# A change to a kernel

A Trainium2 kernel in raw Bass. Each change is traced through the code before it is run; then its result is given, and at the end why.

## The inputs

From the reference program:

~~~python
D_MODEL = 1024
BATCH = 1
SEQ = 1024
DEPTH = 1
DEC_BATCH = 8
DEC_SEQ = 4
PAST_LEN = 1024
PAGE_SIZE = 128
D_MIX = D_MODEL
D_A = D_MIX // 2
A_GROUPS = 8
A_GDIM = D_A // A_GROUPS
CHUNK = 128
D_B = D_MIX - D_A
NSA_HEADS = 8
HEAD_DIM = D_B // NSA_HEADS
NSA_KV_HEADS = 2
HPG = NSA_HEADS // NSA_KV_HEADS
KV_DIM = NSA_KV_HEADS * HEAD_DIM
CMP_LEN = 32
CMP_STRIDE = 16
CMP_HID = 2 * HEAD_DIM
SEL_BLOCK = 64
SEL_TOP = 16
WINDOW = 512
QBLOCK = 128
REL_BUCKETS = 32
REL_MAX_DIST = 128
MEM_LEN = 256
XA_HEADS = 4
XA_HEAD_DIM = D_MODEL // XA_HEADS
D_FF = 2816
CONV_W = 3
D_IN = 2 * D_A + D_B + 6 * KV_DIM + 3 * NSA_HEADS
NORM_EPS = 1e-6
NEG_INF = -1e30
FORCE_BONUS = 1e4
kernel_name = 'nsa_gmlp_hybrid_step'
~~~

## The kernel

This version passes the check below. Parts that the changes do not touch are left out, as marked.

~~~python
import math
from contextlib import ExitStack
import numpy as np
import concourse.bass as bass
from concourse import mybir
F32 = mybir.dt.float32
F32R = mybir.dt.float32r
I32 = mybir.dt.int32
ALU = mybir.AluOpType
ACT = mybir.ActivationFunctionType
AX = mybir.AxisListType
P = 128
D = 1024
KD = D // P
SEQ = 1024
NS, TS = 8, 4
T = SEQ + NS * TS
# ... lines 18 to 20 left out
DA = 512
AG, AGD = 8, 64
H, HKV, HPG, HD = 8, 2, 4, 64
KV = HKV * HD
# ... lines 25 to 37 left out
TMW = 2 * DA + 2 * KV + 3 * H
VECS, VECW = 2048, 768
# ... lines 40 to 46 stand in the diff
O_TMP = O_VT + TILES * 2 * KV
O_CP = O_TMP + 2 * D
TOP = O_CP + 63 + 128 + 504 + 1024 + 1
def rows_of(t):
    return P if t < TILES - 1 else SROWS
class Chain:
    def __init__(self, eng, sem):
        self.eng, self.sem, self.n = eng, sem, 0
    def __call__(self, ins):
        self.n += 1
        ins.then_inc(self.sem, 1)
        self.eng.wait_ge(self.sem, self.n)
PIECES = [(0, FREE3), (FREE3, 2 * FREE3), (2 * FREE3, T)]
class FeatureNorm:
    def __init__(self, nc, K, tag, x, gain, pieces, sq, root, bank, adds=3, chunks=KD):
        S = K.sem
        self.chunks, self.halves = chunks, chunks // 4
        self.nc, self.K, self.x, self.gain, self.pieces, self.sq, self.r, self.bank, self.adds = \
            nc, K, x, gain, pieces, sq, root, bank, adds
        self.squared, self.summed, self.total, self.std = (S(f"{tag}_{n}") for n in ("squares", "sums", "total", "std"))
        self.rstd, self.scaled, self.linked = (S(f"{tag}_{n}") for n in ("rstd", "scaled", "dve"))
    def square(self, act, p, h):
        a, b = self.pieces[p]
        if h == 0 and p >= len(self.sq):
            act.wait_ge(self.total, p + 1 - len(self.sq))
        self.nc.scalar.activation(self.sq[p % len(self.sq)][:, 4 * h:4 * h + 4, 0:b - a], self.x[:, 4 * h:4 * h + 4, a:b],
                                  ACT.Square).then_inc(self.squared, 1)
    def add_up(self, dve, p):
        a, b = self.pieces[p]
        sq = self.sq[p % len(self.sq)]
        dve.wait_ge(self.squared, self.halves * (p + 1))
        for i in range(self.adds):
            w = self.chunks >> (i + 1)
            if i:
                dve.wait_ge(self.linked, (self.adds - 1) * p + i)
            add = self.nc.vector.tensor_tensor(sq[:, 0:w, 0:b - a], sq[:, 0:w, 0:b - a], sq[:, w:2 * w, 0:b - a], ALU.add)
            add.then_inc(self.linked if i + 1 < self.adds else self.summed, 1)
    def spread(self, pe, p):
        a, b = self.pieces[p]
        pe.wait_ge(self.summed if self.adds else self.squared, p + 1 if self.adds else self.halves * (p + 1))
        if p:
            pe.wait_ge(self.std, p)
        n = self.chunks >> self.adds
        for c in range(n):
            last = self.nc.tensor.matmul(self.bank[:, 0:b - a], self.K.ones[:, :], self.sq[p % len(self.sq)][:, c, 0:b - a],
                                         start=c == 0, stop=c == n - 1)
        last.then_inc(self.total, 1)
    def root(self, act, p, free=None):
        a, b = self.pieces[p]
        act.wait_ge(self.total, p + 1)
        if p >= len(self.r):
            act.wait_ge(*(free or (self.scaled, p - 1)))
        self.nc.scalar.activation(self.r[p % len(self.r)][:, 0:b - a], self.bank[:, 0:b - a], ACT.Sqrt, bias=self.K.eps[:, 0:1],
                                  scale=1.0 / (P * self.chunks)).then_inc(self.std, 1)
    def invert(self, dve, p):
        a, b = self.pieces[p]
        r = self.r[p % len(self.r)][:, 0:b - a]
        dve.wait_ge(self.std, p + 1)
        self.nc.vector.reciprocal(r, r).then_inc(self.rstd, 1)
        dve.wait_ge(self.rstd, p + 1)
    def scale(self, dve, p, dst):
# ... lines 108 to 113 left out
def gather(sp, K, half, name, first=0, count=NS // 2):
# ... lines 115 to 128 left out
def gating_operands(K, I):
    tmp = K.top[:, O_TMP:O_TMP + 2 * D]
    cp = K.top[:, O_CP:TOP]
    ws = tmp[:, 2 * DA:].rearrange("p (g t) -> p g t", g=AG)
# ... lines 133 to 137 left out
def mixer_parts(nc):
    WR = TMW - 2 * DA
    with ExitStack() as mem:
        sb = lambda name, shape, side="left": mem.enter_context(nc.sbuf_tensor(name, shape, F32R, side=side))
# ... lines 142 to 145 left out
        low, high = sb("mix_x_low", [P, KD, T], "right"), sb("mix_x_high", [P, KD, T], "right")
# ... lines 147 to 151 left out
    return high, low, wv, wr, early, late
def output_parts(nc):
    with ExitStack() as mem:
        sb = lambda name, shape: mem.enter_context(nc.sbuf_tensor(name, shape, F32R))
# ... lines 156 to 162 stand in the diff
    WR = TMW - 2 * DA
    CHUNKS = 4 + KD
    L = VECS + VECW
    high, low, wv, wr, early, late = K.mix_parts
    rstd = K.big[:, O_HT + 2 * KD * T:O_HT + 2 * KD * T + T]
    x, m, fm, vt = K.x_all, K.top[:, O_M:O_FM], K.top[:, O_FM:O_VT], K.top[:, O_VT:O_TMP]
# ... lines 169 to 172 left out
    sq = [m[:, v_at + 1536:v_at + 1536 + KD * 384].rearrange("p (c n) -> p c n", c=KD)]
    oh, vec = fm[:BUCKETS + 1, 0:L], fm[:H, L:2 * L]
    lng, lnb = tmp[:, 0:DA], tmp[:, DA:2 * DA]
    ws = tmp[:, 2 * DA:].rearrange("p (g t) -> p g t", g=AG)
# ... lines 177 to 192 left out
    f_high, f_low, done, taken, u_made = S("fm_w_high"), S("fm_w_low"), S("fm_product"), S("fm_taken"), S("u_made")
    oh_came, product, rows, stored = S("bias_came"), S("bias_product"), S("bias_rows"), S("bias_dram")
    cuts = [(a, min(a + 512, L)) for a in range(0, L, 512)]
    def landing(i):
# ... lines 197 to 204 left out
    with nc.Block() as block:
        @block.sync
        def _(sp):
            def weights(i):
                if i in (2, 3, 4, 5) or i >= 8:
                    sp.wait_ge(f_low, i - 1)
                sp.dma_start(landing(i), I["w_fm"][i]).then_inc(f_came[i % 2 + (2 if i >= 6 else 0)], 16)
# ... lines 212 to 277 left out
        def _(pe):
# ... lines 279 to 309 left out
            def bias(b):
# ... lines 311 to 366 left out
        def _(act):
# ... lines 368 to 372 left out
            def weights(i):
                act.wait_ge(f_came[i % 2 + (2 if i >= 6 else 0)], 16 * ((i if i < 6 else i - 6) // 2 + 1))
                nc.scalar.activation(part(i, 0), landing(i), ACT.Copy).then_inc(f_high, 1)
# ... lines 376 to 559 left out
    for to, of in [(w2[v], I["w_cmp2"][v]) for v in range(2)] + [(pe_t[v], I["pe_cmp"][v]) for v in range(2)] + \
                  [(b1, I["b_cmp1"]), (b2k, I["b2k"]), (b2v, I["b2v"].to_broadcast([P, P]))]:
        sp.dma_start(to, of).then_inc(K.cmp_came, 16)
def compress_phase(nc, K, I):
    S = K.sem
# ... lines 565 to 572 left out
    first, hidden, second, out, biased = S("cmp_first"), S("cmp_hidden"), S("cmp_second"), S("cmp_out"), S("cmp_bias")
    pe_w1, summed, vch = S("cmp_pe_product"), S("cmp_pe_sums"), S("cmp_dve")
    terms = ar[:, 16384:18432].rearrange("p (q h) -> p q h", h=P)
    c = K.x_tail
    ones, sums = c[:, 168:169], [c[:, 320 + P * v:320 + P * (v + 1)] for v in range(2)]
# ... lines 578 to 708 left out
    for to, of in [(K.big[:, O_HT + 12288:O_HT + 12288 + I["oh_s"].shape[1]], I["oh_s"]), (dq, I["dq"]), (gm, I["gmat"]),
                   (mn, I["mask_new"]), (mw, I["mask_win"]), (ovl[:NCMP], I["overlap"]), (jj, I["jidx"])] + \
                  [(t4[32 * q:32 * q + 32, :], I["rel_bias"]) for q in range(4)]:
        sp.dma_start(to, of).then_inc(K.sample_came, 16)
    for half in range(2):
# ... lines 714 to 716 left out
def sample_attention(nc, K, I):
    S = K.sem
# ... lines 719 to 735 left out
    pready, turned, ptaken, pv, otaken = S("sa_probs"), S("sa_turned"), S("sa_pt"), S("sa_pv"), S("sa_o")
# ... lines 737 to 741 left out
    with nc.Block() as block:
# ... lines 743 to 753 left out
        def _(pe):
# ... lines 755 to 760 left out
            def score(half):
# ... lines 762 to 765 left out
                for kind in range(6):
                    for n in range(4):
                        s = 4 * half + n
                        bank, a, keys = ((2, 64, K.KCS[:, s, :]), (2, 0, K.FM[:, 6, SEQ:T]), (2, 32, K.FM[:, 7, SEQ:T]),
# ... lines 770 to 924 left out
def prompt_attention(nc, K, I):
    S = K.sem
    ar = K.big[:, O_HT:BIG]
    first = K.first_strips
# ... lines 929 to 938 left out
    turned, copied, pv, o_taken = S("pa_turned"), S("pa_turned_taken"), S("pa_pv"), S("pa_o_taken")
# ... lines 940 to 954 left out
    with nc.Block() as block:
# ... lines 956 to 1029 left out
        def _(dve):
            def add(out, scores, bias, least):
# ... lines 1032 to 1039 left out
            def close(n, g):
# ... lines 1041 to 1043 left out
                top = 992 + P * i
# ... lines 1045 to 1077 left out
        def _(act):
# ... lines 1079 to 1097 left out
            def out(n):
                j, i = STEPS[n]
                act.wait_ge(pv, n + 1)
                nc.scalar.activation(K.BT[:, j, i * P:(i + 1) * P], K.bank[7][:, (n % 4) * P:(n % 4 + 1) * P], ACT.Copy).then_inc(o_taken, 1)
# ... lines 1102 to 1110 left out
                    exp(m, 1)
def mix_output(nc, K, I, O, mkt, mv, qx):
# ... lines 1113 to 1119 stand in the diff
    acc = K.top[:, O_VT + 4 * D:O_VT + 4 * D + T]
    x_sq = [FM[:, 4 * T + T * u:4 * T + T * (u + 1)] for u in range(2)]
    spare = K.big[:, O_HT + 2 * KD * T:BIG]
    r_tok = spare[:, 704:712]
    mem_r = K.memory_std
    gated = FeatureNorm(nc, K, "gated", K.U, K.gains[:, 1, 0:4], PIECES,
# ... lines 1126 to 1135 left out
    w_came, w_split, w_made = [S(f"out_w{u}") for u in range(2)], S("out_w_high"), S("out_w_low")
    ht_high, ht_low = S("out_in_high"), S("out_in_low")
    wo_done, added, x_high, x_low = S("wo_product"), S("wo_added"), S("xq_in_high"), S("xq_in_low")
    squared, summed, total, std, inverted = S("xa_squares"), S("xa_sums"), S("xa_total"), S("xa_std"), S("xa_inverted")
    q_done, q_taken = S("xq_product"), S("xq_taken")
    BANKS = [(0, 1, 6), (7, 2, 3)]
# ... lines 1142 to 1152 left out
    with nc.Block() as block:
# ... lines 1154 to 1173 left out
        def _(act):
            def weights(n):
                act.wait_ge(w_came[n % 2], 16 * (n // 2 + 1))
                if n == 1:
                    act.wait_ge(mem_done, 14)
                if n >= 2:
                    freed(act, n - 2)
                nc.scalar.activation(w_high[:, n % 2], landing[n % 2], ACT.Copy).then_inc(w_split, 1)
# ... lines 1182 to 1206 left out
            for j in range(4):
                h, t = j // 2, j % 2
                nc.scalar.activation(mv[:, t, h * 512:(h + 1) * 512], K.bank[2 + j][:, :], ACT.Copy,
                                     scale=r_tok[:, 4 * t:4 * t + 1]).then_inc(mv_taken, 1)
# ... lines 1211 to 1288 left out
        def _(pe):
# ... lines 1290 to 1300 left out
            def terms(n, k, x, high, low):
                a, b = PIECES[x]
                ws = slice(k * P, (k + 1) * P)
                for m, (wt, h) in enumerate(((w_high, high), (w_high, low), (w_low, high))):
                    last = nc.tensor.matmul(K.bank[BANKS[n % 2][x]][:, 0:b - a], wt[:, n % 2, ws], h[:, a:b],
                                            start=k + m == 0, stop=k == KD - 1 and m == 2)
                return last
# ... lines 1308 to 1343 left out
            def spread(p):
                a, b = PIECES[p]
                pe.wait_ge(summed, KD - 1)
                if p == 2:
                    pe.wait_ge(std, 1)
                nc.tensor.matmul(K.bank[4 + p % 2][:, 0:b - a], K.ones[:, :], acc[:, a:b], start=True, stop=True).then_inc(total, 1)
# ... lines 1350 to 1361 left out
            for n in range(KD + 1, N):
                pe.wait_ge(w_made, n + 1)
                for x in range(3):
# ... lines 1365 to 1368 left out
                    if n == KD + 1 and x == 0:
                        spread(2)
class CrossSample:
    def __init__(self, K):
        S = K.sem
# ... lines 1374 to 1382 stand in the diff
        self.tmp = big[:, O_HT + 2 * KD * T:O_HT + 2 * KD * T + 1544]
        assert O_FM + 12288 + 2048 <= TOP
        self.k_came, self.v_came = ([S(f"xs_{x}{n}") for n in range(NS)] for x in "kv")
        self.zeroed, self.q_ready = S("xs_zeroed"), S("xs_q")
    def load_keys(self, sp, I, n):
        sp.dma_start(self.kr[n], I["mem_kt"][n]).then_inc(self.k_came[n], 16)
    def load_values(self, sp, I, n):
        sp.dma_start(self.vr[n], I["mem_v"][n].rearrange("(m p) n -> p m n", p=P)).then_inc(self.v_came[n], 16)
def cross_prompt(nc, K, I, qx, mkt, mv, sample):
    S = K.sem
# ... lines 1393 to 1398 left out
    turned, taken, pv, o_taken, vch = S("xp_turned"), S("xp_turned_taken"), S("xp_pv"), S("xp_o_taken"), S("xp_dve")
    with nc.Block() as block:
# ... lines 1401 to 1407 left out
        def _(pool):
            nc.gpsimd.memset(sample.qbd, 0.0).then_inc(sample.zeroed, 1)
# ... lines 1410 to 1451 left out
        def _(dve):
# ... lines 1453 to 1469 left out
            dve.wait_ge(sample.zeroed, 1)
            for c in range(KD):
                nc.vector.tensor_copy(sample.qbd[:, c, :, 4 * (c // 2):4 * (c // 2) + 4],
                                      qx[:, c, SEQ:T].rearrange("p (n q) -> p n q", n=NS)).then_inc(sample.q_ready, 1)
            for t in range(n):
                for b in range(2):
                    dve.wait_ge(turned, 2 * t + b + 1)
                    if t >= 2:
                        dve.wait_ge(pv, 2 * (t - 1))
# ... lines 1479 to 1485 left out
        def _(act):
# ... lines 1487 to 1495 left out
            def out(t):
                for b in range(2):
                    act.wait_ge(pv, 2 * t + b + 1)
                    nc.scalar.activation(K.HT[:, 4 * b:4 * b + 4, t * P:(t + 1) * P],
                                         K.bank[6 + b][:, :].rearrange("p (c n) -> p c n", c=4), ACT.Copy).then_inc(o_taken, 1)
            exp(0)
            exp(1)
            for t in range(n):
                if t:
                    out(t - 1)
# ... lines 1506 to 1558 stand in the diff
                last.then_inc(o_turned, 1)
# ... lines 1560 to 1565 stand in the diff
                nc.vector.tensor_scalar(st[:, 1:2], st[:, 0:1], -(XHD ** -0.5), None, ALU.mult).then_inc(neg, 1)
                dve.wait_ge(exps, half + 1)
                link(nc.vector.reciprocal(st[:, 3:4], st[:, 2:3]))
# ... lines 1569 to 1576 stand in the diff
                    last = nc.vector.tensor_copy(K.HT[:, c, SEQ + 16 * half:SEQ + 16 * half + 16].rearrange("p (n q) -> p n q", n=4), src)
                link(last)
        @block.scalar
        def _(act):
            for half in range(2):
                act.wait_ge(neg, half + 1)
                if half:
# ... lines 1584 to 1593 stand in the diff
    landing = sb("ff_weights", [P, 2, D])
    sq = sb("ff_squares", [P, KD, FREE3])
    w_high = sb("ff_weights_high", [P, 2, D], F32R)
    w_low = sb("ff_weights_low", [P, 2, D], F32R, side="right")
    a_high, a_low = sb("ff_act_high", [P, SLOTS, T], F32R, side="right"), sb("ff_act_low", [P, SLOTS, T], F32R, side="right")
    d_landing = sb("ff_down", [P, D], side="right")
    d_high, d_low = sb("ff_down_high", [P, 2, D], F32R, side="right"), sb("ff_down_low", [P, 2, D], F32R, side="right")
    ext, ct = sb("ff_row", [P, 1074], side="right")[:, :], sb("ff_conv", [P, T], side="right")[:, :]
    cpt = sb("ff_small", [P, 848], side="right")
    root = [K.x_tail[:, 256:608], K.x_tail[:, 608:960], sb("ff_root", [P, FREE3], side="right")[:, :]]
    prev = cpt[:, 0:FC * 16].rearrange("p (c n) -> p c n", c=FC)
    co = cpt[:, 352:352 + FC * 18].rearrange("p (c n) -> p c n", c=FC)
    cwb = cpt[:, 752:752 + FC * 4].rearrange("p (c n) -> p c n", c=FC)
# ... lines 1607 to 1614 stand in the diff
    conv_done, gelu_done, vch = S("ff_conv_done"), S("ff_gelu"), S("ff_dve")
    act_made, act_split, act_low = S("ff_act"), S("ff_act_high_made"), S("ff_act_low_made")
    d_came, d_split, d_low_made = S("ff_down_came"), S("ff_down_high_made"), S("ff_down_low_made")
    down_done, down_taken = S("ff_down_product"), S("ff_down_taken")
    norm = FeatureNorm(nc, K, "fin", K.XT, K.gains[:, 5, :], ENDS, [sq], root[:2], K.bank[5])
    end_sq, end_sum = S("fin_end_squares"), S("fin_end_sums")
    E = len(ENDS) - 1
    PRODUCTS = 3 * KD
# ... lines 1623 to 1625 left out
    def down_place(c):
        if c >= FC - 2:
            return w_high[:, c % 2, :], w_low[:, c % 2, :]
        return d_high[:, c % 2, :], d_low[:, c % 2, :]
    parts = [(p, c, c + (4 if p < E else 2)) for p in range(E + 1) for c in range(0, KD, 4 if p < E else 2)]
# ... lines 1631 to 1637 stand in the diff
            sp.dma_start(cwb, I["conv_wb"]).then_inc(small, 16)
            sp.dma_start(d_landing[:, :], I["w_down"][0]).then_inc(d_came, 16)
# ... lines 1640 to 1646 stand in the diff
                        if d < FC:
                            sp.wait_ge(d_low_made, d)
                            sp.dma_start(d_landing[:, :], I["w_down"][d]).then_inc(d_came, 16)
            sp.wait_ge(conv_done, FC)
            sp.dma_start(O["conv"], co).then_inc(K.out_sem, 16)
            for n, (p, c, e) in enumerate(parts):
                a, b = ENDS[p]
                sp.wait_ge(norm.scaled, n + 1)
                sp.dma_start(O["y"][:, c:e, a:b], K.XT[:, c:e, a:b]).then_inc(K.out_sem, 16)
            sp.wait_ge(K.out_sem, 16 * K.outs(1 + len(parts)))
# ... lines 1657 to 1663 stand in the diff
                h, l = down_place(c)
                nc.gpsimd.tensor_tensor(l, d_landing[:, :], h, ALU.subtract).then_inc(d_low_made, 1)
            def activation(c):
                pool.wait_ge(act_split, c + 1)
                nc.gpsimd.tensor_tensor(a_low[:, c % SLOTS], ct, a_high[:, c % SLOTS], ALU.subtract).then_inc(act_low, 1)
            weights(0, 0)
# ... lines 1670 to 1681 left out
        def _(pe):
            def products(c, s, x):
                a, b = PIECES[x]
                for k in range(KD):
                    ws = slice(k * P, (k + 1) * P)
                    for n, (wt, h) in enumerate(((w_high, high), (w_high, low), (w_low, high))):
                        last = nc.tensor.matmul(K.bank[3 * s + x][:, 0:b - a], wt[:, s, ws], h[:, k, a:b],
                                                start=k + n == 0, stop=k == KD - 1 and n == 2)
# ... lines 1690 to 1696 stand in the diff
                    last.then_inc(done, 1)
            def down_part(bank, p, o, chunks, first, end):
                a, b = p
                at = slice(o * P, (o + 1) * P)
                for e, c in enumerate(chunks):
# ... lines 1702 to 1706 left out
            def down(g):
                pe.wait_ge(act_low, 2 * g + 2)
                pe.wait_ge(d_low_made, 2 * g + 2)
                for p in range(3):
                    for o in range(KD):
# ... lines 1712 to 1714 left out
                        down_part(K.bank[6 + n % 2], PIECES[p], o, (2 * g, 2 * g + 1), True, True).then_inc(down_done, 1)
            def last_down():
# ... lines 1717 to 1726 left out
                for p in range(len(ENDS)):
                    for o in range(KD):
# ... lines 1729 to 1733 left out
                        if p and o == 3:
                            norm.spread(pe, p - 1)
                pe.wait_ge(norm.std, E)
                pe.wait_ge(end_sum, 2)
                a, b = ENDS[E]
                for n, c in enumerate((0, 4, 5, 6, 7)):
                    if c:
# ... lines 1741 to 1772 stand in the diff
                down(g)
                up_and_gate(2 * g + 3)
            up_and_gate(FC - 2)
            up_and_gate(FC - 1)
            last_down()
# ... lines 1778 to 1799 stand in the diff
                    weights(0, c + 1)
                if c % 2 and c < FC - 1:
# ... lines 1802 to 1810 left out
                act.wait_ge(gate_done, c + 1)
# ... lines 1812 to 1816 left out
                nc.scalar.activation(a_high[:, c % SLOTS], ct, ACT.Copy).then_inc(act_split, 1)
# ... lines 1818 to 1823 left out
            act.wait_ge(norm.total, E)
            for c in range(KD):
                act.wait_ge(down_taken, LAST + KD * E + c + 1)
                nc.scalar.activation(sq[:, c, 0:b - a], K.XT[:, c, a:b], ACT.Square).then_inc(end_sq, 1)
            norm.root(act, E, (norm.scaled, 2 * (E - 1)))
        @block.vector
        def _(dve):
            count = [0]
            def link(ins):
# ... lines 1833 to 1842 stand in the diff
                nc.vector.tensor_copy(es[:, :, 0:2], prev[:, c, :].rearrange("p (n q) -> p n q", q=2))
                dve.wait_ge(up_done, c + 1)
                n = SEQ - 2 * FREE3
                nc.vector.tensor_tensor(ext[:, 2:2 + FREE3], K.bank[0][:, 0:FREE3], root[0], ALU.mult)
                nc.vector.tensor_tensor(ext[:, 2 + FREE3:2 + 2 * FREE3], K.bank[1][:, 0:FREE3], root[1], ALU.mult)
                nc.vector.tensor_tensor(ext[:, 2 + 2 * FREE3:2 + SEQ], K.bank[2][:, 0:n], root[2][:, 0:n], ALU.mult)
                nc.vector.tensor_tensor(es[:, :, 2:6], K.bank[2][:, n:FREE3].rearrange("p (n q) -> p n q", n=NS),
                                        root[2][:, n:FREE3].rearrange("p (n q) -> p n q", n=NS), ALU.mult).then_inc(up_taken, 1)
# ... lines 1851 to 1860 left out
                nc.vector.scalar_tensor_tensor(cs, es[:, :, 2:6], wt[2], cs, ALU.mult, ALU.add).then_inc(conv_done, 1)
            def gate(c):
# ... lines 1863 to 1866 left out
                dve.wait_ge(gate_done, c + 1)
# ... lines 1868 to 1870 left out
            def add(g):
                for p, (a, b) in enumerate(PIECES):
                    for o in range(KD):
                        n = g * TILE + p * KD + o
                        dve.wait_ge(down_done, n + 1)
                        if g and n % TILE == 0:
# ... lines 1877 to 1898 stand in the diff
                conv(c)
                gate(c)
            for g in range(PAIRS - 2):
                conv(2 * g + 2)
                add(g)
# ... lines 1904 to 1918 left out
            for p, (a, b) in enumerate(ENDS):
                for o in range(KD):
                    n = p * KD + o
                    dve.wait_ge(down_done, LAST + n + 1)
                    nc.vector.tensor_tensor(K.XT[:, o, a:b], K.bank[n % 4][:, 0:b - a], K.XT[:, o, a:b], ALU.add).then_inc(down_taken, 1)
# ... lines 1924 to 1927 left out
                    if p == E and o in (5, 6):
# ... lines 1929 to 1933 left out
                        nc.vector.tensor_tensor(sq[:, 0:w, 0:b - a], sq[:, 0:w, 0:b - a], sq[:, w:2 * w, 0:b - a],
                                                ALU.add).then_inc(end_sum, 1)
# ... lines 1936 to 1940 left out
def program(nc, I, O):
    ctx = ExitStack()
    with ctx:
        K = Places()
        K.n_out, K.page_regs = 0, None
        first_part, K.sems = ExitStack(), []
# ... lines 1947 to 1949 left out
        K.sem = phase_sem
        sb = lambda name, shape, dt=F32: ctx.enter_context(nc.sbuf_tensor(name, shape, dt))
        K.ident = sb("ident", [P, P])
        K.ones = sb("ones", [P, P])
        K.gains = sb("gains", [P, 6, KD])
        K.GT = sb("gates_by_token", [P, TILES, 3 * H])
        K.GS = sb("gates_by_head", [P, H, TILES - 1, 3])
        K.stat = sb("stat", [P, 3, 3 * TILES])
        K.eps = sb("eps", [P, 1])
        K.rtok = K.stat[:, 0, 2 * TILES:3 * TILES]
        K.table = sb("table", [BUCKETS + 1, H])
        K.page_table = sb("pages", [1, NS * NPAGE], I32)
        K.n_pool = I["pool_sel"].shape[0]
        x_place, big_place, top_place = ExitStack(), ExitStack(), ExitStack()
        K.mix_parts = mixer_parts(nc)
        K.out_parts = output_parts(nc)
        x = x_place.enter_context(nc.sbuf_tensor("x", [P, TILES * D], F32, side="right"))
        K.big = big_place.enter_context(nc.sbuf_tensor("big", [P, BIG], F32, side="right"))
        K.top = top_place.enter_context(nc.sbuf_tensor("top", [P, TOP], F32))
        K.ps = ctx.enter_context(nc.psum_tensor("ps", [P, 8 * 512], F32))
        K.bank = [K.ps[:, 512 * b:512 * (b + 1)] for b in range(8)]
        K.XT = x[:, 0:KD * T].rearrange("p (c n) -> p c n", c=KD)
        K.HT = K.big[:, O_HT:O_W].rearrange("p (k n) -> p k n", k=KD)
        K.x_all = x
        K.U = K.top[:, O_M:O_M + 4 * T].rearrange("p (c n) -> p c n", c=4)
        K.V = K.top[:, O_M + TILES * DA:O_FM].rearrange("p (t n) -> p t n", t=TILES)
        K.BT = K.top[:, O_M + TILES * DA:O_M + TILES * DA + 4 * T].rearrange("p (c n) -> p c n", c=4)
        K.FM = K.top[:, O_FM:O_VT].rearrange("p (c n) -> p c n", c=8)
        K.VT = K.top[:, O_VT:O_TMP].rearrange("p (t n) -> p t n", t=TILES)
        cp = K.top[:, O_CP:TOP]
        K.KCP, K.VCP = cp[:, 0:63], cp[:, 64:192]
        K.KCS = cp[:, 192:696].rearrange("p (n c) -> p n c", n=NS)
        K.VCS = cp[:, 696:1720].rearrange("p (n c) -> p n c", n=NS)
        K.vec_dram = nc.dram_tensor("bias_rows", [H, VECS + VECW], F32).ap()
        K.gates_dram = nc.dram_tensor("sample_gates", [SROWS, 3 * H], F32).ap()
        K.out_sem, K.gates_sem, K.wtm_sem, K.gating_sem, K.x_came = (
            ctx.enter_context(nc.semaphore(name)) for name in
            ("outputs_written", "gates_in_dram", "token_major_weights", "gating_operands", "x_came_again"))
        K.slots = [a.rearrange("p (v n) -> p v n", v=2) for a in (x[:, 0:8192], K.big[:, O_HT:O_HT + 8192])]
        K.slots_came = [K.sem(f"pages_half{i}") for i in range(2)]
# ... lines 1990 to 1992 left out
        K.sample_small = (e[:, 0:128], e[:, 128:256], e[:, 256:384].rearrange("p (h n) -> p h n", h=2), e[:, 384:401],
                          e[:, 402:406], e[:, 408:416], e[:, 416:422].rearrange("p (h b) -> p h b", h=2), e[:, 424:438])
        K.cmp_small = ([c[:, 64 * v:64 * (v + 1)] for v in range(2)], [c[:, 128 + 16 * v:144 + 16 * v] for v in range(2)],
                       c[:, 160:162], c[:, 162:163], c[:, 192:320], c[:, 164:166])
        K.cmp_came = K.sem("compress_operands")
        K.cmp_w1 = [a.rearrange("p (q h) -> p q h", h=P) for a in (t, K.big[:, O_HT + 10240:O_HT + 12288])]
        K.cmp_w1_came = [K.sem(f"cmp_w{v}_came") for v in range(2)]
        K.sample_came = K.sem("sample_operands")
        K.sample_o = K.big[:, BIG - 256:BIG].rearrange("p (h n) -> p h n", h=2)
        K.memory = K.top[:, O_FM + 4 * T:O_FM + 4 * T + KD * MEM].rearrange("p (c n) -> p c n", c=KD)
        K.memory_std = x[:, KD * T:KD * T + MEM]
        K.mem_first, K.mem_first_came = K.big[:, BIG - D:BIG], ctx.enter_context(nc.semaphore("mem_first_came"))
        K.first_strips = ([x[:, STRS * g:STRS * (g + 1)] for g in range(2)],
                          [x[:, 2 * STRS + STRW * g:2 * STRS + STRW * (g + 1)] for g in range(2)], K.sem("pa_strip0"))
        K.pools = {"cmp": I["pool_cmp"], "sel": I["pool_sel"]}
        K.windows = [(K.V[:, 0:4, :], K.V[:, 4:8, :]),
                     tuple(K.big[:, O_HT + 8192 + 2048 * i:O_HT + 10240 + 2048 * i].rearrange("p (n t) -> p n t", n=4) for i in range(2))]
        K.windows_came = [K.sem(f"windows{i}") for i in range(2)]
# ... lines 2011 to 2037 left out
        mkt = K.top[:, O_FM:O_FM + 2048].rearrange("p (k n) -> p k n", k=KD)
        mv = K.top[:, O_FM + 2048:O_FM + 4096].rearrange("p (t n) -> p t n", t=2)
# ... lines 2040 to 2056 stand in the diff
    exact = BUCKETS // 2
    large = exact + (np.log(np.maximum(n, 1) / exact) / math.log(MAXDIST / exact) * (BUCKETS - exact)).astype(np.int64)
# ... lines 2059 to 2079 left out
    for half in range(2):
# ... lines 2081 to 2096 left out
def kernel(**inputs):
# ... lines 2098 to 2150 left out
    arrays, I, O = {}, {}, {}
# ... lines 2152 to 2154 left out
        I[n] = nc.dram_tensor(f"in_{n}", a.shape, mybir.dt.from_np(a.dtype), kind="ExternalInput").ap()
    for n, s in shapes.items():
        O[n] = nc.dram_tensor(f"out_{n}", s, F32, kind="ExternalOutput").ap()
# ... lines 2158 to 2177 left out
~~~

## The check

Each version is built for the chip and then run in the instruction-level simulator with its race detector on. The run must end, and the outputs must be finite and agree with the reference within bounds. A version can fail by a data race, a semaphore race, a deadlock, NaN or inf, wrong values, a read of memory that it has not written, or a refusal by the build. The simulator fills memory that was never written with NaN and refuses most reads of bytes that still belong to an earlier tile.

## Change 1, to the kernel above

~~~diff
--- before.py
+++ after.py
@@ -40,7 +40,7 @@
 STRS, STRW = 1920, 640
 O_HT = 0
 O_W = O_HT + KD * T
-BIG = O_W + KD * TMW
+BIG = O_W + KD * TMW + 64
 O_M = 0
 O_FM = O_M + TILES * D
 O_VT = O_FM + 8 * T
@@ -156,7 +156,10 @@
         x3_high, x3_low = sb("out_x_high", [P, 4, T]), sb("out_x_low", [P, 4, T])
         sb("out_pad", [P, O_VT - 8 * T])
         w_high, w_low = sb("out_w_high", [P, 2, D]), sb("out_w_low", [P, 2, D])
-    return x3_high, x3_low, w_high, w_low
+    with ExitStack() as mem:
+        mem.enter_context(nc.sbuf_tensor("first_pad", [P, 2 * KD * T], F32))
+        first = mem.enter_context(nc.sbuf_tensor("first_xo", [P, 2, D], F32))
+    return x3_high, x3_low, w_high, w_low, first
 def mixer_inputs(nc, K, I, O):
     S = K.sem
     GROUPS = [(0, 384), (384, 768), (768, T)]
@@ -1113,7 +1116,7 @@
     S = K.sem
     M, FM = K.top[:, O_M:O_FM], K.top[:, O_FM:O_VT]
     in_high, in_low = K.mix_parts[0], K.mix_parts[1]
-    x3_high, x3_low, w_high, w_low = K.out_parts
+    x3_high, x3_low, w_high, w_low = K.out_parts[:4]
     xg = K.memory
     landing = [FM[:, 6336 + D * u:6336 + D * (u + 1)] for u in range(2)]
     ring = [K.mem_first, landing[0], landing[1], K.top[:, O_VT + D:O_VT + 2 * D], K.top[:, O_VT + 3 * D:O_VT + 4 * D]]
@@ -1374,9 +1377,9 @@
         top, big = K.top, K.big
         slot = lambda place, o: place[:, o:o + 2048]
         near = [slot(top, o) for o in (4160, 6208, O_FM + 4096, O_FM + 6144, O_FM + 8192, O_FM + 10240)]
-        after = [slot(top, o) for o in (0, 2048, O_FM, O_FM + 2048)] + [slot(big, O_W + 4096), slot(big, O_W + 6144)]
-        keys = near[:4] + after[2:]
-        values = near[4:] + after[:2] + near[:4]
+        after = [slot(top, o) for o in (0, 2048, O_FM, O_FM + 2048)]
+        keys = near[:3] + near[5:] + after[2:] + near[:2]
+        values = near[3:5] + after[:2] + [near[2], near[5]] + after[:2]
         self.kr = [x.rearrange("p (c m) -> p c m", c=KD) for x in keys]
         self.vr = [x.rearrange("p (m n) -> p m n", m=2) for x in values]
         self.qbd = slot(top, O_FM + 12288).rearrange("p (c n r) -> p c n r", c=KD, n=NS)
@@ -1506,53 +1509,63 @@
                 if t + 2 < n:
                     exp(t + 2)
             out(n - 1)
-def cross_sample(nc, K, I, sample, load_weights):
+def cross_sample(nc, K, I, sample, landing, w_came):
     S = K.sem
     kr, vr, qbd, tmp, k_came, v_came = sample.kr, sample.vr, sample.qbd, sample.tmp, sample.k_came, sample.v_came
     px, pt, ox, st = tmp[:, 0:256], tmp[:, 256:512].rearrange("p (m r) -> p m r", m=2), tmp[:, 512:1536], tmp[:, 1536:1544]
     k_used = S("xs_keys_used")
     neg, exps, probs, turned, taken = S("xs_negmax"), S("xs_exp"), S("xs_probs"), S("xs_turned"), S("xs_turned_taken")
     pv, o_taken, o_turned, vch = S("xs_pv"), S("xs_o_taken"), S("xs_o_turned"), S("xs_dve")
+    low, high = K.mix_parts[0], K.mix_parts[1]
+    parted = S("xs_prompt_high")
     with nc.Block() as block:
         @block.sync
         def _(sp):
             for n in range(2, 4):
                 sample.load_values(sp, I, n)
-            for n in range(4, NS):
+            for n in range(4, 6):
                 sample.load_keys(sp, I, n)
-            for n in range(4, NS):
-                sp.wait_ge(k_used, n - 3)
+            for n in range(6, NS):
+                sp.wait_ge(k_used, n - 5)
+                sample.load_keys(sp, I, n)
+            for n in range(4, 6):
+                sp.wait_ge(k_used, n - 1)
                 sample.load_values(sp, I, n)
-            sp.wait_ge(pv, 2)
-            load_weights(sp, 0, 4)
-            sp.wait_ge(k_used, NS)
-            load_weights(sp, 4, KD)
+            for n in range(6, NS):
+                sp.wait_ge(pv, n - 3)
+                sample.load_values(sp, I, n)
+            for c in range(2):
+                sp.dma_start(landing[c], I["w_xo"][c]).then_inc(w_came[c], 16)
         @block.tensor
         def _(pe):
             pe.wait_ge(sample.q_ready, KD)
             for half in range(2):
                 if half:
                     pe.wait_ge(exps, half)
-                for x in range(4):
-                    n = 4 * half + x
-                    pe.wait_ge(k_came[n], 16)
-                    for c in range(KD):
+                for c in range(KD):
+                    for x in range(4):
+                        n = 4 * half + x
+                        if c == 0:
+                            pe.wait_ge(k_came[n], 16)
                         last = nc.tensor.matmul(K.bank[0][32 * x:32 * x + 32, 0:MEM], qbd[:, c, n, :], kr[n][:, c, :],
                                                 start=c == 0, stop=c == KD - 1)
-                    last.then_inc(k_used, 1)
+                        if c == KD - 1:
+                            last.then_inc(k_used, 1)
                 pe.wait_ge(probs, half + 1)
                 for m in range(2):
                     last = nc.tensor.transpose(K.bank[1][:, m * P:(m + 1) * P], px[:, m * P:(m + 1) * P], K.ident[:, :])
                 last.then_inc(turned, 1)
                 pe.wait_ge(taken, half + 1)
-                for x in range(4):
-                    n = 4 * half + x
-                    pe.wait_ge(v_came[n], 16)
-                    for b in range(2):
-                        for m in range(2):
+                for b in range(2):
+                    for m in range(2):
+                        for x in range(4):
+                            n = 4 * half + x
+                            if b + m == 0:
+                                pe.wait_ge(v_came[n], 16)
                             last = nc.tensor.matmul(K.bank[2 + b][32 * x:32 * x + 32, :], pt[:, m, 32 * x:32 * x + 32],
                                                     vr[n][:, m, b * 512:(b + 1) * 512], start=m == 0, stop=m == 1)
-                    last.then_inc(pv, 1)
+                            if b + m == 2:
+                                last.then_inc(pv, 1)
                 pe.wait_ge(o_taken, half + 1)
                 for c in range(KD):
                     last = nc.tensor.transpose(K.bank[4 + c // 4][:, (c % 4) * P:(c % 4 + 1) * P], ox[:, c * P:(c + 1) * P], K.ident[:, :])
@@ -1560,6 +1573,10 @@
         @block.vector
         def _(dve):
             link = Chain(dve, vch)
+            def lows(first, last):
+                for c in range(first, last):
+                    dve.wait_ge(parted, c + 1)
+                    nc.vector.tensor_tensor(low[:, c, 0:SEQ], K.HT[:, c, 0:SEQ], high[:, c, 0:SEQ], ALU.subtract)
             for half in range(2):
                 dve.wait_ge(k_used, 4 * half + 4)
                 link(nc.vector.tensor_reduce(st[:, 0:1], K.bank[0][:, 0:MEM], AX.X, ALU.max))
@@ -1569,8 +1586,10 @@
                 nc.vector.tensor_scalar(px, px, st[:, 3:4], None, ALU.mult).then_inc(probs, 1)
                 dve.wait_ge(turned, half + 1)
                 nc.vector.tensor_copy(pt, K.bank[1][:, 0:2 * P].rearrange("p (m r) -> p m r", m=2)).then_inc(taken, 1)
+                lows(4 * half, 4 * half + 3)
                 dve.wait_ge(pv, 4 * half + 4)
                 nc.vector.tensor_copy(ox, K.ps[:, 1024:2048]).then_inc(o_taken, 1)
+                lows(4 * half + 3, 4 * half + 4)
                 dve.wait_ge(o_turned, half + 1)
                 for c in range(KD):
                     src = K.bank[4 + c // 4][:, (c % 4) * P:(c % 4 + 1) * P].rearrange("p (n r) -> p n r", n=4)[:, :, 4 * (c // 2):4 * (c // 2) + 4]
@@ -1584,10 +1603,12 @@
                     act.wait_ge(turned, half)
                 nc.scalar.activation(px, K.bank[0][:, 0:MEM], ACT.Exp, bias=st[:, 1:2], scale=XHD ** -0.5,
                                      accum_out=st[:, 2:3]).then_inc(exps, 1)
+                for c in range(4 * half, 4 * half + 4):
+                    nc.scalar.activation(high[:, c, 0:SEQ], K.HT[:, c, 0:SEQ], ACT.Copy).then_inc(parted, 1)
 SLOTS = 4
 PAIRS = FC // 2
 ENDS = [(x, x + T // 4) for x in range(0, T, T // 4)]
-def cross_output_and_ffn(nc, K, I, O, w, w_came, mem):
+def cross_output_and_ffn(nc, K, I, O, came, mem):
     S = K.sem
     sb = lambda name, shape, dt=F32, **side: mem.enter_context(nc.sbuf_tensor(name, shape, dt, **side))
     high, low = sb("ff_in_high", [P, KD, T], F32R), sb("ff_in_low", [P, KD, T], F32R)
@@ -1607,8 +1628,13 @@
     es = ext[:, 1026:1074].rearrange("p (n q) -> p n q", n=NS)
     cs = ct[:, SEQ:T].rearrange("p (n q) -> p n q", n=NS)
     xo_done, added, high_made, low_made = S("xo_product"), S("xo_added"), S("xo_high"), S("xo_low")
-    xnorm = FeatureNorm(nc, K, "ffn", K.XT, K.gains[:, 4, :], PIECES, [sq], root, K.bank[5])
-    came = [S(f"ff_{s}_came") for s in ("up", "gate")]
+    xo_high, xo_low, first_xo = K.mix_parts[1], K.mix_parts[0], K.out_parts[4]
+    flat = sq.rearrange("p c n -> p (c n)")
+    acc, x_sq = flat[:, 0:T], flat[:, T:2 * T]
+    sample_high, sample_low = S("xo_sample_high"), S("xo_sample_low")
+    squared, summed, total, std, inverted = S("ffn_squares"), S("ffn_sums"), S("ffn_total"), S("ffn_std"), S("ffn_inverted")
+    XB = KD // 2
+    BANKS = [(0, 1, 2), (5, 6, 7)]
     w_split, low_done = ([S(f"ff_{s}_{x}") for s in ("up", "gate")] for x in ("high", "low"))
     small, zeroed = S("ff_small_came"), S("ff_zeroed")
     up_done, gate_done, up_taken = S("ff_up"), S("ff_gate"), S("ff_up_taken")
@@ -1631,7 +1657,11 @@
     with nc.Block() as block:
         @block.sync
         def _(sp):
+            for n in range(2, KD):
+                sp.wait_ge(low_done[n % 2], n // 2)
+                sp.dma_start(landing[:, n % 2], I["w_xo"][n]).then_inc(came[n % 2], 16)
             for x, name in enumerate(("w_up", "w_gate")):
+                sp.wait_ge(low_done[x], XB)
                 sp.dma_start(landing[:, x], I[name][0]).then_inc(came[x], 16)
             sp.wait_ge(xo_done, PRODUCTS)
             sp.dma_start(prev, I["conv_prev"]).then_inc(small, 16)
@@ -1640,7 +1670,7 @@
             for c in range(1, FC + 1):
                 for x, name in enumerate(("w_up", "w_gate")):
                     if c < FC:
-                        sp.wait_ge(low_done[x], c)
+                        sp.wait_ge(low_done[x], XB + c)
                         sp.dma_start(landing[:, x], I[name][c]).then_inc(came[x], 16)
                     if c % 2 == 0:
                         d = c - 1 + x
@@ -1657,7 +1687,7 @@
         @block.gpsimd
         def _(pool):
             def weights(s, c):
-                pool.wait_ge(w_split[s], c + 1)
+                pool.wait_ge(w_split[s], XB + c + 1)
                 nc.gpsimd.tensor_tensor(w_low[:, s], landing[:, s], w_high[:, s], ALU.subtract).then_inc(low_done[s], 1)
             def down(c):
                 pool.wait_ge(d_split, c + 1)
@@ -1690,7 +1720,7 @@
                 return last
             def up_and_gate(c):
                 for s, (done, taken) in enumerate(((up_done, up_taken), (gate_done, act_made))):
-                    pe.wait_ge(low_done[s], c + 1)
+                    pe.wait_ge(low_done[s], XB + c + 1)
                     pe.wait_ge(taken, c)
                     for x in range(3):
                         last = products(c, s, x)
@@ -1741,32 +1771,44 @@
                         pe.wait_ge(end_sq, c + 1)
                     last = nc.tensor.matmul(K.bank[5][:, 0:b - a], K.ones[:, :], sq[:, c, 0:b - a], start=n == 0, stop=n == 4)
                 last.then_inc(norm.total, 1)
-            for p, (a, b) in enumerate(PIECES):
-                for c in range(KD):
-                    n = KD * p + c
-                    if p == 0:
-                        pe.wait_ge(w_came[c], 16)
-                    if n >= 4:
-                        pe.wait_ge(added, n - 3)
+            def terms(bank, slot, x, k, high, low):
+                a, b = PIECES[x]
+                ws = slice(k * P, (k + 1) * P)
+                for m, (wt, h) in enumerate(((w_high, high), (w_high, low), (w_low, high))):
+                    last = nc.tensor.matmul(K.bank[bank][:, 0:b - a], wt[:, slot, ws], h[:, k, a:b],
+                                            start=k + m == 0, stop=k == KD - 1 and m == 2)
+                return last
+            def spread(p, bank):
+                a, b = PIECES[p]
+                nc.tensor.matmul(K.bank[bank][:, 0:b - a], K.ones[:, :], acc[:, a:b], start=True, stop=True).then_inc(total, 1)
+            for n in range(KD):
+                pe.wait_ge(low_done[n % 2], n // 2 + 1)
+                for x in range(3):
+                    if n == 0 and x == 2:
+                        pe.wait_ge(sample_low, 1)
+                    if n >= 2:
+                        pe.wait_ge(added, 3 * (n - 2) + x + 1)
                     for k in range(KD):
-                        last = nc.tensor.matmul(K.bank[(6, 7, 1, 4)[n % 4]][:, 0:b - a], w[:, c, k, :], K.HT[:, k, a:b],
-                                                start=k == 0, stop=k == KD - 1)
+                        last = terms(BANKS[n % 2][x], n % 2, x, k, xo_high, xo_low)
                     last.then_inc(xo_done, 1)
-                    if p and c == 3:
-                        xnorm.spread(pe, p - 1)
-            for s in range(2):
-                pe.wait_ge(low_done[s], 1)
+            pe.wait_ge(low_done[0], XB + 1)
+            pe.wait_ge(added, 3 * (KD - 1))
+            for k in range(KD):
+                pe.wait_ge(low_made, k + 1)
+                for x in range(3):
+                    last = terms(x, 0, x, k, high, low)
+            last.then_inc(up_done, 1)
+            pe.wait_ge(added, PRODUCTS)
+            pe.wait_ge(summed, KD - 1)
+            spread(0, 6)
+            spread(1, 7)
+            pe.wait_ge(low_done[1], XB + 1)
             for x in range(3):
-                pe.wait_ge(low_made, KD * (x + 1))
-                for s, done in enumerate((up_done, gate_done)):
-                    if s == 1 and x == 2:
-                        pe.wait_ge(xnorm.std, 3)
-                    last = products(0, s, x)
-                    if x == 2:
-                        last.then_inc(done, 1)
+                last = products(0, 1, x)
                 if x == 0:
-                    pe.wait_ge(added, PRODUCTS)
-                    xnorm.spread(pe, 2)
+                    pe.wait_ge(std, 1)
+                    spread(2, 6)
+            last.then_inc(gate_done, 1)
             up_and_gate(1)
             for g in range(PAIRS - 2):
                 up_and_gate(2 * g + 2)
@@ -1778,22 +1820,32 @@
         @block.scalar
         def _(act):
             def weights(s, c):
-                act.wait_ge(came[s], 16 * c + 16)
+                act.wait_ge(came[s], 16 * (XB + c) + 16)
                 nc.scalar.activation(w_high[:, s], landing[:, s], ACT.Copy).then_inc(w_split[s], 1)
             def down(c):
                 act.wait_ge(d_came, 16 * c + 16)
                 nc.scalar.activation(down_place(c)[0], d_landing[:, :], ACT.Copy).then_inc(d_split, 1)
+            def xo_weights(n):
+                act.wait_ge(came[n % 2], 16 * (n // 2 + 1))
+                nc.scalar.activation(w_high[:, n % 2], (first_xo if n < 2 else landing)[:, n % 2], ACT.Copy).then_inc(w_split[n % 2], 1)
+            xo_weights(0)
+            nc.scalar.activation(xo_high[:, :, SEQ:T], K.HT[:, :, SEQ:T], ACT.Copy).then_inc(sample_high, 1)
+            xo_weights(1)
+            for c in range(KD):
+                act.wait_ge(xo_done, 3 * (c + 1))
+                if c + 2 < KD:
+                    xo_weights(c + 2)
+                else:
+                    weights(c % 2, 0)
+                act.wait_ge(added, 3 * (c + 1))
+                if c > 1:
+                    act.wait_ge(summed, c - 1)
+                nc.scalar.activation(x_sq if c else acc, K.XT[:, c, :], ACT.Square).then_inc(squared, 1)
+                nc.scalar.activation(high[:, c, :], K.XT[:, c, :], ACT.Copy, scale=K.gains[:, 4, c:c + 1]).then_inc(high_made, 1)
             for p, (a, b) in enumerate(PIECES):
-                for c in range(KD):
-                    act.wait_ge(added, KD * p + c + 1)
-                    nc.scalar.activation(high[:, c, a:b], K.XT[:, c, a:b], ACT.Copy, scale=K.gains[:, 4, c:c + 1]).then_inc(high_made, 1)
-                    if c == 5:
-                        xnorm.square(act, p, 0)
-                xnorm.square(act, p, 1)
-                xnorm.root(act, p)
-                if p == 0:
-                    weights(0, 0)
-                    weights(1, 0)
+                act.wait_ge(total, p + 1)
+                nc.scalar.activation(root[p][:, 0:b - a], K.bank[(6, 7, 6)[p]][:, 0:b - a], ACT.Sqrt, bias=K.eps[:, 0:1],
+                                     scale=1.0 / D).then_inc(std, 1)
             for c in range(FC):
                 act.wait_ge(up_done, c + 1)
                 if c + 1 < FC:
@@ -1833,10 +1885,12 @@
                 count[0] += 1
                 ins.then_inc(vch, 1)
                 dve.wait_ge(vch, count[0])
-            def low_part(n):
-                (a, b), c = PIECES[n // KD], n % KD
-                dve.wait_ge(high_made, n + 1)
-                nc.vector.scalar_tensor_tensor(low[:, c, a:b], K.XT[:, c, a:b], K.gains[:, 4, c:c + 1], high[:, c, a:b],
+            def xo_weights(n):
+                dve.wait_ge(w_split[n % 2], n // 2 + 1)
+                nc.vector.tensor_tensor(w_low[:, n % 2], (first_xo if n < 2 else landing)[:, n % 2], w_high[:, n % 2], ALU.subtract).then_inc(low_done[n % 2], 1)
+            def low_part(c):
+                dve.wait_ge(high_made, c + 1)
+                nc.vector.scalar_tensor_tensor(low[:, c, :], K.XT[:, c, :], K.gains[:, 4, c:c + 1], high[:, c, :],
                                                ALU.mult, ALU.subtract).then_inc(low_made, 1)
             def conv(c):
                 wt = [cwb[:, c, x:x + 1] for x in range(4)]
@@ -1877,22 +1931,26 @@
                             dve.wait_ge(down_taken, n)
                         nc.vector.tensor_tensor(K.XT[:, o, a:b], K.bank[6 + n % 2][:, 0:b - a], K.XT[:, o, a:b],
                                                 ALU.add).then_inc(down_taken, 1)
+            xo_weights(0)
+            dve.wait_ge(sample_high, 1)
+            nc.vector.tensor_tensor(xo_low[:, :, SEQ:T], K.HT[:, :, SEQ:T], xo_high[:, :, SEQ:T], ALU.subtract).then_inc(sample_low, 1)
+            xo_weights(1)
+            for c in range(KD):
+                for x, (a, b) in enumerate(PIECES):
+                    dve.wait_ge(xo_done, 3 * c + x + 1)
+                    nc.vector.tensor_tensor(K.XT[:, c, a:b], K.bank[BANKS[c % 2][x]][:, 0:b - a], K.XT[:, c, a:b], ALU.add).then_inc(added, 1)
+                if c + 2 < KD:
+                    xo_weights(c + 2)
+                if c:
+                    dve.wait_ge(squared, c + 1)
+                    if c > 1:
+                        dve.wait_ge(summed, c - 1)
+                    nc.vector.tensor_tensor(acc, acc, x_sq, ALU.add).then_inc(summed, 1)
+                low_part(c)
             for p, (a, b) in enumerate(PIECES):
-                for c in range(KD):
-                    n = KD * p + c
-                    dve.wait_ge(xo_done, n + 1)
-                    nc.vector.tensor_tensor(K.XT[:, c, a:b], K.bank[(6, 7, 1, 4)[n % 4]][:, 0:b - a], K.XT[:, c, a:b],
-                                            ALU.add).then_inc(added, 1)
-                    if n >= 2:
-                        low_part(n - 2)
-                    if p and c == 1:
-                        xnorm.add_up(dve, p - 1)
-                    if p and c == 5:
-                        xnorm.invert(dve, p - 1)
-            low_part(PRODUCTS - 2)
-            low_part(PRODUCTS - 1)
-            xnorm.add_up(dve, 2)
-            xnorm.invert(dve, 2)
+                dve.wait_ge(std, p + 1)
+                nc.vector.reciprocal(root[p][:, 0:b - a], root[p][:, 0:b - a]).then_inc(inverted, 1)
+            dve.wait_ge(inverted, 3)
             dve.wait_ge(small, 32)
             dve.wait_ge(zeroed, 1)
             for c in range(2):
@@ -2040,17 +2098,14 @@
         qx = K.big[:, O_W:O_W + KD * T].rearrange("p (c n) -> p c n", c=KD)
         mix_output(nc, K, I, O, mkt, mv, qx)
         sample = CrossSample(K)
-        xo = K.big[:, O_W:O_W + KD * D].rearrange("p (c k n) -> p c k n", c=KD, k=KD)
-        xo_came = [K.sem(f"xo_w{c}") for c in range(KD)]
-        def load_xo(sp, first, last):
-            for c in range(first, last):
-                sp.dma_start(xo[:, c], I["w_xo"][c]).then_inc(xo_came[c], 16)
+        landing = [K.out_parts[4][:, c] for c in range(2)]
+        w_came = [K.sem(f"ff_{x}_came") for x in ("up", "gate")]
         cross_prompt(nc, K, I, qx, mkt, mv, sample)
-        cross_sample(nc, K, I, sample, load_xo)
+        cross_sample(nc, K, I, sample, landing, w_came)
         top_place.close()
         big_place.close()
         with ExitStack() as mem:
-            cross_output_and_ffn(nc, K, I, O, xo, xo_came, mem)
+            cross_output_and_ffn(nc, K, I, O, w_came, mem)
         x_place.close()
 def bucket(dist):
     n = np.maximum(dist, 0)
~~~

### Trace

1. Hunks in order.
- BIG grows by 64 columns; the views cut from its end (`mem_first`, `sample_o`) move with it.
- `output_parts` returns a fifth handle, `first_xo`, behind a pad of 2·KD·T columns; `mix_output` takes `[:4]`.
- `CrossSample` re-deals key and value slots and drops two slots in `big`.
- `cross_sample`: new load order, matmul loops swapped, ACT/DVE split `K.HT` into `mix_parts`, two w_xo chunks loaded.
- `cross_output_and_ffn`: output product in high/low terms, `came` passed in, new norm, banks (0,1,2)/(5,6,7), counts shifted by XB=4.
- `program` drops `xo` and its eight semaphores.

2. Layout. KD·T=8448, O_W=8448, TMW=1304, so BIG=8448+10432+64=18944. O_FM=9216, O_VT=17664, O_TMP=19968, O_CP=22016, TOP=23736. Does the growth fit? top+big+x is 23736+18944+9216=51896 columns. The FFN phase holds left 16896+2048+2816+2048=23808, right 2048+8448+1024+4096+1074+1056+848+352=18946, and x 9216: 51970. In bytes that is 207584 against 207880, over the same constants (866 columns, 3464 B). Totals are 211048 and 211344, below the limit of about 208 KiB. The FFN phase was unchanged and larger, so space closes.

3. Does `first_xo` coincide with the later `landing`? It starts 16896 columns past the base of `top`; after `top` closes, `ff_in_high` and `ff_in_low` take 16896 columns and `ff_weights` follows directly. The two are the same 2048 columns. In `cross_sample` these are FM+7680 to FM+9728, inside value slots 0 and 1 (FM+6144, FM+8192).

4. Slots by hand. Keys: 4160, 6208, FM+4096, FM+10240, FM, FM+2048, 4160, 6208. Values: FM+6144, FM+8192, 0, 2048, FM+4096, FM+10240, 0, 2048. Key 6 waits `k_used`≥1 and key 7 waits 2, which free keys 0 and 1. Values 4 and 5 wait 3 and 4, freeing keys 2 and 3. Values 6 and 7 wait `pv`≥3 and 4, freeing values 2 and 3. The w_xo loads follow `pv`≥4, so values 0 and 1 have been read. Second-half keys need no `pv`, and values 2 and 3 go first on the queue, so no cycle arises. The loads inside `cross_prompt` are left out; the six regions they fill remain the same set, `near`.

5. Do the swapped loops break accumulation? For each c, x=0..3 writes partitions 32x of bank 0 with `start=c == 0`. The Trainium skill's PSUM page says the clear covers the bank times the written quadrants, and groups in different quadrants are independent. Each x owns a quadrant. For values, b picks bank 2 or 3, again one quadrant per x. `if b + m == 2` increments `pv` four times, for n in order, after the last read. Sound.

6. The split of HT. `low, high = K.mix_parts[0], K.mix_parts[1]` and later `xo_high, xo_low = K.mix_parts[1], K.mix_parts[0]` agree. The pad lines of `mixer_parts` are left out; the sizes fit mix_high at big 0..8448 (HT itself) and mix_low at 8448..16896 (old qx), with `tmp` from 16896. Then `lows` subtracts in place, after `parted`≥c+1, so ACT has read the chunk. qx was last read in `cross_prompt`, copied into qbd. Sample columns SEQ:T are untouched by `lows`. ACT writes four chunks after each exp and DVE waits for them only after `exps`; no cycle. DVE's `link(last)` follows the final `lows` in each half.

7. Do FFN tensors trample xo_high/xo_low? On the right, `w_low` takes BIG-2048=16896..18944, exactly clear; that is what the 64 columns buy. `a_high`, `a_low` and `d_landing` lie lower, over the operands. `prev`, `cwb` and `d_landing` loads follow `sp.wait_ge(xo_done, PRODUCTS)`, with 24 increments as before. `a_high` follows gate products. The pool's zeroing of `ext` is in left-out lines; in the old code `ext` also lay over HT during the products, so it needed an order there too, but the wait is not visible.

8. Weights ring. n=0: `came[0]`≥16, ACT writes w_high slot 0, DVE writes w_low, `low_done[0]`=1, PE starts. n=2: the load waits `low_done[0]`≥1; ACT writes w_high after `xo_done`≥3, so PE n=0 is done. n=6: `low_done[0]`≥3, `came[0]`=64. At c=6 `weights(0, 0)` waits 80, supplied by w_up after `low_done[0]`≥4; `xo_done`≥21 means n=6 has finished reading slot 0. The pool then waits `w_split[0]`≥5. DVE's four increments precede the pool's fifth through that chain, so the mixed incrementers of `low_done` stay ordered. Slot 1 runs alike with n=7 and `xo_done`≥24.

9. PE banks. n≥2 waits `added`≥3(n-2)+x+1, the drain of the same bank. n=0, x=2 is the only first-trip access to sample columns and waits `sample_low`; later n follow it. After the ring, banks 0–2 were last used by n=6: `added`≥21. Banks 6 and 7 by n=7: `added`≥24 before `spread(0, 6)`, and bank 5 is covered for gate x=2. `spread(2, 6)` waits `std`≥1, so Sqrt p=0 has read bank 6. Gate products use 3, 4, 5. No collision.

10. Norm sums. c=0 squares into `acc`; c=1 into `x_sq`; DVE at c=1 waits `squared`≥2. c=2: ACT waits `summed`≥1 before overwriting x_sq, DVE waits `summed`≥1 before re-reading acc. c=7: `summed` reaches 7=KD-1, what PE waits. The Vector page's same-engine stale-read warning is met by those waits; `low_part` is guarded by `high_made`, which follows `added`. Reciprocals wait `std` and end in `inverted`≥3 before conv. Scale 1/D equals the old 1/(P·8).

11. Deadlock across ACT/DVE: at c, ACT does the weights copy before waiting `added`; DVE adds, then waits `w_split`, then `squared`. Each wait is met by an earlier action of the other. At c=6, w_up's load needs DVE's n=6, done at its c=4. Closed.

12. Build points. `sq.rearrange` is called on a tensor handle; the language shows `tensor.rearrange`. The w_xo destination becomes [P, D], where it was [P, KD, P]; the host shape is left out, so a shape complaint cannot be excluded. The products are F32R against F32R; the ones product is F32 against F32. Legal.

13. Weighing: no fault was followed to an end. The riskiest access is the reuse of HT and qx bytes as split operands beneath the FFN's right-side tensors, closed by the 64 columns and `sp.wait_ge(xo_done, PRODUCTS)`. Residual doubt sits in the hidden pads, the pool's zeroing wait and the w_xo shape. The forecast is a pass.

Verdict before the run: it passes the check (chance of passing: 79 in 100).

### Result

The version passed the check. It also gave the right result on a Trainium2 chip.

## Why change 1 passed

A near version read memory that it had not written, or went out of bounds:

~~~text
RuntimeError: Attempt to read data for sbuf tensor ff_weights (id: 36) accessed memory that's potentially conflicting with
  - top (line 2023, 
~~~

From that version to this one:

~~~diff
--- before.py
+++ after.py
@@ -157,5 +157,8 @@
         sb("out_pad", [P, O_VT - 8 * T])
         w_high, w_low = sb("out_w_high", [P, 2, D]), sb("out_w_low", [P, 2, D])
-    return x3_high, x3_low, w_high, w_low
+    with ExitStack() as mem:
+        mem.enter_context(nc.sbuf_tensor("first_pad", [P, 2 * KD * T], F32))
+        first = mem.enter_context(nc.sbuf_tensor("first_xo", [P, 2, D], F32))
+    return x3_high, x3_low, w_high, w_low, first
 def mixer_inputs(nc, K, I, O):
     S = K.sem
@@ -1114,5 +1117,5 @@
     M, FM = K.top[:, O_M:O_FM], K.top[:, O_FM:O_VT]
     in_high, in_low = K.mix_parts[0], K.mix_parts[1]
-    x3_high, x3_low, w_high, w_low = K.out_parts
+    x3_high, x3_low, w_high, w_low = K.out_parts[:4]
     xg = K.memory
     landing = [FM[:, 6336 + D * u:6336 + D * (u + 1)] for u in range(2)]
@@ -1626,5 +1629,5 @@
     cs = ct[:, SEQ:T].rearrange("p (n q) -> p n q", n=NS)
     xo_done, added, high_made, low_made = S("xo_product"), S("xo_added"), S("xo_high"), S("xo_low")
-    xo_high, xo_low = K.mix_parts[1], K.mix_parts[0]
+    xo_high, xo_low, first_xo = K.mix_parts[1], K.mix_parts[0], K.out_parts[4]
     flat = sq.rearrange("p c n -> p (c n)")
     acc, x_sq = flat[:, 0:T], flat[:, T:2 * T]
@@ -1825,5 +1828,5 @@
             def xo_weights(n):
                 act.wait_ge(came[n % 2], 16 * (n // 2 + 1))
-                nc.scalar.activation(w_high[:, n % 2], landing[:, n % 2], ACT.Copy).then_inc(w_split[n % 2], 1)
+                nc.scalar.activation(w_high[:, n % 2], (first_xo if n < 2 else landing)[:, n % 2], ACT.Copy).then_inc(w_split[n % 2], 1)
             xo_weights(0)
             nc.scalar.activation(xo_high[:, :, SEQ:T], K.HT[:, :, SEQ:T], ACT.Copy).then_inc(sample_high, 1)
@@ -1885,5 +1888,5 @@
             def xo_weights(n):
                 dve.wait_ge(w_split[n % 2], n // 2 + 1)
-                nc.vector.tensor_tensor(w_low[:, n % 2], landing[:, n % 2], w_high[:, n % 2], ALU.subtract).then_inc(low_done[n % 2], 1)
+                nc.vector.tensor_tensor(w_low[:, n % 2], (first_xo if n < 2 else landing)[:, n % 2], w_high[:, n % 2], ALU.subtract).then_inc(low_done[n % 2], 1)
             def low_part(c):
                 dve.wait_ge(high_made, c + 1)
@@ -2096,5 +2099,5 @@
         mix_output(nc, K, I, O, mkt, mv, qx)
         sample = CrossSample(K)
-        landing = [K.top[:, 2 * KD * T + D * c:2 * KD * T + D * (c + 1)] for c in range(2)]
+        landing = [K.out_parts[4][:, c] for c in range(2)]
         w_came = [K.sem(f"ff_{x}_came") for x in ("up", "gate")]
         cross_prompt(nc, K, I, qx, mkt, mv, sample)
~~~

The change could most easily have broken at the first two `w_xo` chunks. They are loaded in `cross_sample`, while `top` is open, and read in `cross_output_and_ffn`, after `top_place.close()`, where `ff_weights` takes the same columns: 2·KD·T = 16896 past the base, 2·D long.

The near version wrote those bytes through `K.top[:, 2 * KD * T + D * c:...]` and read them through `landing[:, n % 2]`. The message says that a read of `ff_weights` met memory potentially conflicting with `top`. The rule comes from the message and the check: the simulator refuses most reads, under one tensor, of bytes that still belong to an earlier tensor whose place it has taken.

The passing version writes through `landing = [K.out_parts[4][:, c] for c in range(2)]` and reads through `(first_xo if n < 2 else landing)[:, n % 2]` on both ACT and DVE, so writer and reader share the name `first_xo`. From n=2 on, the sync queue writes `landing` itself before it is read.

Addresses and waits are the same in both versions: `w_came[c]` reaches 16 before ACT reads, and the loads follow the waits `pv`≥3 and 4, after values 0 and 1 were used. On a chip the near version would likely read the same bytes (not run).

The trace in hindsight. Step 3 came nearest: it found that `first_xo` and `ff_weights` "are the same 2048 columns". It did not say that the reads go by the name `first_xo` for n < 2, which is what decides the case; step 8 ran the ring without naming the tensor read. So the pass was forecast without closing the ownership risk.

Recounted: 51896 and 51970 columns, 18944 = 16896+2048, `came[0]` 80 at `weights(0, 0)`, `summed` 7 all hold. 

Steps 4, 6 and 7 leaned on left-out lines: the early loads, the pads of `mixer_parts`, the pool's zeroing wait. The result settles these for the check, and step 12's doubts about `sq.rearrange` and the `w_xo` shape: the build accepted them.

To carry over. When a load is moved ahead of the close of one tensor and its bytes are used after another tensor opens over them, check that writer and readers use the same tensor handle, on every engine that reads, as well as the same address and semaphore.
